# A change to a kernel

A Trainium2 kernel in raw Bass. Each change is traced through the code before it is run; then its result is given, and at the end why.

## The inputs

From the reference program:

~~~python
D_MODEL = 1024
BATCH = 1
SEQ = 256
DEPTH = 1
PLE_DIM = 256
EPS = 1e-6
SSD_HEADS = 16
SSD_HEAD_DIM = 64
SSD_INNER = SSD_HEADS * SSD_HEAD_DIM
SSD_GROUPS = 2
SSD_STATE = 64
SSD_CONV = 4
SSD_CHUNK = 128
SSD_CONV_CH = SSD_INNER + 2 * SSD_GROUPS * SSD_STATE
ATT_HEADS = 16
ATT_HEAD_DIM = 64
ATT_INNER = ATT_HEADS * ATT_HEAD_DIM
MOBA_BLOCK = 256
MOBA_TOPK = 3
MOBA_QCHUNK = 16
ROPE_THETA = 10000.0
IN_SPLITS = (SSD_INNER, SSD_CONV_CH, SSD_HEADS, ATT_INNER, ATT_INNER, ATT_INNER, D_MODEL, D_MODEL)
IN_WIDTH = 7440
N_GROUPS = 4
EXPERTS_PER_GROUP = 8
TOPK_IN_GROUP = 2
D_EXPERT = 256
CHUNK = 64
HEAD_SIZE = 64
D_RWKV = D_MODEL
N_RWKV_HEADS = D_RWKV // HEAD_SIZE
D_CONV = D_MODEL
CONV_WIDTH = 31
D_DECAY_LORA = 64
D_AAA_LORA = 64
D_GATE_LORA = 128
D_FF = 4 * D_MODEL
N_BRANCHES = 2
RMS_EPS = 1e-6
LN_EPS = 1e-5
GN_EPS = 64e-5
DECAY_OFFSET = 0.5
COL_RKV = 3 * D_RWKV
COL_GLU = 2 * D_CONV
COL_GATE = N_BRANCHES * D_MODEL
_drawn_inputs = setup_inputs
def setup_inputs(seed=0):
    out = dict(first_inputs(seed))
    for name, value in second_inputs(seed + 1).items():
        if name != "x":
            out[name + "_2"] = value
    return out
def setup_inputs(seed=0):
    import zlib
    import numpy as np
    out = dict(_drawn_inputs(seed))
    spreads = {}
    factors = {'b_router_group': 8.0,
     'b_router_expert': 3.037,
     'ple_norm_w': 5.988,
     'b_gate_2': 3.402,
     'aaa_a0_2': 4.016,
     'k_k_2': 47.617,
     'k_a_2': 3.591,
     'ln_x_g_2': 4.08,
     'ln_x_b_2': 8.0,
     'conv_b_2': 4.31,
     'conv_ln_g_2': 3.192,
     'conv_ln_b_2': 8.0,
     'norm_ff_g_2': 3.181}
    for name, (base, spread) in spreads.items():
        noise = np.random.default_rng([zlib.crc32(name.encode()), seed]).standard_normal(out[name].shape)
        drawn = base * np.exp(spread * noise) if base else spread * noise
        out[name] = __import__('jax').numpy.asarray(drawn.astype(out[name].dtype))
    for name, factor in factors.items():
        out[name] = (out[name] * factor).astype(out[name].dtype)
    return out
~~~

## The kernel

This version passes the check below. Parts that the changes do not touch are left out, as marked.

~~~python
import math
from contextlib import ExitStack
import numpy as np
import concourse.bass as bass
from concourse import mybir
F32 = mybir.dt.float32
F32R = mybir.dt.float32r
I32 = mybir.dt.int32
ALU = mybir.AluOpType
ACT = mybir.ActivationFunctionType
AX = mybir.AxisListType
ds = bass.ds
P = 128
SEQ = 256
NT = SEQ // P
D = 1024
KC = D // P
# ... lines 18 to 22 left out
TW = 512
QF = 2 * TW
RING = 4
MOE_RING = 12
PROJ_RING = 6
C_Z, C_XBC, C_DT, C_Q, C_K, C_V, C_GS, C_GA = 0, 1024, 2304, 2320, 3344, 4368, 5392, 6416
NH, DH = 16, 64
# ... lines 30 to 36 left out
Q_MOE = Q_OUT + 8
N_EXP = 32
DE = 256
Q_PLE = Q_MOE + 6 * N_EXP
Q_GATE = Q_PLE
Q_IN2 = Q_GATE + 8
# ... lines 43 to 53 left out
        at = sum(x.shape[1] for x in parts)
# ... lines 55 to 84 left out
        self.eng, self.sem, self.base, self.n = eng, sem, 0, 0
    def mark(self, ins):
        ins.then_inc(self.sem, 1)
        self.n += 1
    def settle(self):
        self.eng.wait_ge(self.sem, self.base + self.n)
    def step(self, ins):
        self.mark(ins)
        self.settle()
# ... lines 94 to 100 left out
class Again:
    def __init__(self, sem, before):
        self.sem, self.before = sem, before
    def at(self, n):
        return self.sem, self.before + n
# ... lines 106 to 119 left out
def at_turn(counts, n, i, per):
    if not per:
# ... lines 122 to 131 stand in the diff
        def sb(name, shape, dt=F32):
            return ctx.enter_context(nc.sbuf_tensor(name, shape, dt))
# ... lines 134 to 136 left out
        whi = sb("whi", [P, RING, QF], F32R)
        wlo = sb("wlo", [P, RING, QF], F32R)
        const = sb("const", [P, N_CONST])
        cols = sb("cols", [P, len(NORMS), KC])
        mul = sb("mul", [P, 3, KC])
        xres = sb("xres", [P, NT, D])
        t0h = sb("t0h", [P, KC, SEQ], F32R)
        t0l = sb("t0l", [P, KC, SEQ], F32R)
        t1h = sb("t1h", [P, 4, SEQ], F32R)
        t1l = sb("t1l", [P, 4, SEQ], F32R)
        proj_at = nc.sbuf_base
        proj = sb("proj", [P, NT, IN_W])
        WORK = 14320
# ... lines 150 to 155 stand in the diff
            return const[:, a:b]
        ident = con("ident")
        def carve(at, *shape):
            n = int(np.prod(shape))
            assert at + n <= WORK, (at, n)
            v = work[:, at:at + n]
            if len(shape) == 1:
                return v
            names = "abcd"[:len(shape)]
            return v.rearrange(f"p ({' '.join(names)}) -> p {' '.join(names)}", **dict(zip(names, shape)))
        def rounded_over(base, name, at, *shape):
            return nc.alloc_sbuf_tensor_at(name, [P, *shape], F32R, offset=base + 4 * at)
# ... lines 168 to 175 left out
        hi_ready = sem("hi_ready")
        lo_by_pool = sem("lo_by_pool")
        lo_by_dve = sem("lo_by_dve")
        quarter_done = sem("quarter_done")
        consts_loaded = sem("consts_loaded")
        x_loaded, early_ready = sem("x_loaded"), sem("early_ready")
        vec_loaded = sem("vec_loaded")
# ... lines 183 to 197 left out
        def wait_low(eng, n, i=0, per=0):
            if Q_MOE - 2 <= n < Q_PLE:
                eng.wait_ge(lo_by_dve, LOW_DONE[n] + per * i)
            else:
                eng.wait_ge(lo_by_dve if split_by_vector(n) else lo_by_pool, at_turn(LOW_DONE, n, i, per))
        def load(sp, n, pairs, i=0, per=0):
# ... lines 204 to 208 left out
        def split_high(act, n, i=0, per=0, width=QF):
            s = n % RING
            full, loaded = raw_event(n)
            act.wait_ge(full, at_turn(RAW_DONE, n, i, per) + loaded)
            wait_from(act, quarter_done, n - RING + 1 + per * i)
            nc.scalar.activation(whi[:, s, 0:width], raw_of(n)[:, 0:width], ACT.Copy).then_inc(hi_ready, 1)
# ... lines 215 to 220 left out
        def times(dst, hi, lo, wh, wl, first, last):
            nc.tensor.matmul(dst, hi, wh, start=first, stop=False)
            nc.tensor.matmul(dst, hi, wl, start=False, stop=False)
            return nc.tensor.matmul(dst, lo, wh, start=False, stop=last)
        def pair_view(buf, n, width):
            return buf[:, n % RING, 0:2 * width].rearrange("p (k n) -> p k n", k=2)
        def wide_quarter(pe, n, q, dst, hi, lo, width=TW, i=0, per=0, begun=False):
# ... lines 228 to 246 left out
        def load_square(sp, n, w, quarters=range(8), order="(k p) n -> p k n"):
            v = w.rearrange(order, k=KC)
            for j in quarters:
                c, q, m = j // 4, j % 4, n + j
                load(sp, m, [(pair_view(raw, m, TW), v[:, 2 * q:2 * q + 2, c * TW:(c + 1) * TW])])
        def square_product(pe, n, hi, lo, waits, turn=None):
            for s, v in waits:
                pe.wait_ge(s, v)
            for c in range(2):
                for q in range(4):
                    if turn is not None and c == 0:
                        pe.wait_ge(*turn.done(2 * q + 2))
                    wide_quarter(pe, n + 4 * c + q, q, bank[2 * c:2 * c + 2], hi, lo)
# ... lines 260 to 272 left out
            def done(self, chunks=KC):
                return self.low, self.chunks + chunks
# ... lines 275 to 286 left out
            def act(self, act, used, chunks=range(KC)):
                wait_from(act, quarter_done, used)
                for k in chunks:
                    if k % 2 == 0:
                        act.wait_ge(*self.written(k // 2 + 1))
                    scale = 1.0 if self.gain is None else self.gain[:, k:k + 1]
                    nc.scalar.activation(self.hi[:, k, :], self.part(k), ACT.Copy if self.gain is None else ACT.Identity,
                                         scale=scale).then_inc(self.high, 1)
# ... lines 295 to 320 left out
            def ready(self, tiles=NT):
                return self.normed, NT * self.scaled_before + tiles
            def act_table(self, act):
                nc.scalar.activation(early[:, self.before:self.before + 1],
                                     ident[:, 0:1] if self.before else early[:, 0:1], ACT.Sqrt)
            def act_squares(self, act, part, ready):
                f = slice(part * D // self.parts, (part + 1) * D // self.parts)
                for t in range(NT):
                    act.wait_ge(*ready(t))
                    at = NT * part + t
                    nc.scalar.activation(self.xn[:, t, f], self.src[:, t, f], ACT.Square,
                                         accum_out=self.stat[:, at:at + 1]).then_inc(self.squared, 1)
            def act_root(self, act):
                act.wait_ge(self.mean, self.before + 1)
                nc.scalar.activation(self.stat[:, 0:NT], self.stat[:, 0:NT], ACT.Sqrt).then_inc(self.root, 1)
            def act(self, act, ready):
                self.act_table(act)
                for part in range(self.parts):
                    self.act_squares(act, part, lambda t: ready(part, t))
                self.act_root(act)
# ... lines 341 to 351 left out
            def dve_factor(self, dve, order):
                self.dve_mean(dve, order)
                self.dve_inverse(dve, order)
            def dve_mean(self, dve, order):
                dve.wait_ge(self.squared, self.all_squared)
                if self.parts == 2:
                    order.step(nc.vector.tensor_tensor(self.stat[:, 0:NT], self.stat[:, 0:NT], self.stat[:, NT:2 * NT],
                                                       ALU.add))
                nc.vector.tensor_scalar(self.stat[:, 0:NT], self.stat[:, 0:NT], 1.0 / D, EPS,
                                        ALU.mult, ALU.add).then_inc(self.mean, 1)
            def dve_inverse(self, dve, order):
                dve.wait_ge(self.root, self.before + 1)
                order.step(nc.vector.reciprocal(self.stat[:, 0:NT], self.stat[:, 0:NT]))
        def gain(name):
            return cols[:, NORMS.index(name), :]
        def chunk_gain(name):
            return cols[:, len(BY_ROW) + BY_CHUNK.index(name), :]
        xn = carve(0, NT, D)
        stat = tiny(0, 8)
# ... lines 371 to 390 left out
        ecum = tiny(298, NT, 16)
# ... lines 392 to 397 stand in the diff
        conv_done, conv_active = sem("conv_done"), sem("conv_active")
# ... lines 399 to 422 left out
        sin_arg, sin_done = sem("sin_arg"), sem("sin_done")
# ... lines 424 to 437 left out
        def sp_block1(sp):
            v = A["x"][0].rearrange("(t p) n -> p t n", p=P)
            sp.dma_start(xres[:, :, 0:TW], v[:, :, 0:TW]).then_inc(x_loaded, 16)
            for p, j in enumerate(TILES1):
                for q in range(4):
                    n = Q_IN + 4 * p + q
                    load(sp, n, [(pair_view(raw, n, IN_TW), in_views(q, j))])
                    if n == Q_IN:
                        sp.dma_start(xres[:, :, TW:D], v[:, :, TW:D]).then_inc(vec_loaded, 16)
            load_square(sp, Q_SSD, A["w_ssd_out"][0])
            load_square(sp, Q_ATT, A["w_attn_out"][0])
            load_square(sp, Q_OUT, A["w_out"][0])
        def row(ap, n):
# ... lines 451 to 457 stand in the diff
            for j, name in enumerate(BY_CHUNK):
                v = A[name] if name == "final_norm_w" else A[name][0]
                act.dma_start(rows[50 + KC * j:50 + KC * (j + 1), :], v.rearrange("(k p) -> k p", k=KC)).then_inc(vec_loaded, 16)
            act.dma_start(rows[0:40, :], A["conv_w"][0].rearrange("w (k p) -> (w k) p", p=P)).then_inc(vec_loaded, 16)
# ... lines 462 to 468 stand in the diff
        def pool_stream(pool):
# ... lines 470 to 487 left out
            with pool.Fori(0, (Q_END - ahead) // 4) as j:
                for q in range(4):
# ... lines 490 to 496 stand in the diff
                wait_from(pe, evac_in, NT * (p - 1))
                for q in range(4):
                    if p == 0:
                        pe.wait_ge(*turn_a.done(2 * q + 2))
# ... lines 501 to 567 left out
                mm = nc.tensor.matmul(bank[6][:, 32 * t + 16:32 * t + 32], con("ones"), dA[:, t, :],
                                      start=True, stop=True)
# ... lines 570 to 619 left out
        def dve_ssd(dve, order):
# ... lines 621 to 627 left out
            for b in range(XCH // 2):
                dve.wait_ge(xbc_turned, b + 1)
                src = bank[4 + b % 4][:, :].rearrange("p (k s) -> p k s", k=2)
# ... lines 631 to 637 stand in the diff
# ... lines 638 to 985 left out
        def lay(at, *shape):
            n = int(np.prod(shape))
            assert at + n <= NT * IN_W
            v = pw[:, at:at + n]
            if len(shape) == 1:
                return v
            names = "abcd"[:len(shape)]
            return v.rearrange(f"p ({' '.join(names)}) -> p {' '.join(names)}", **dict(zip(names, shape)))
# ... lines 994 to 1018 left out
        emb = lay(6600, NT, DE)
        ple = lay(7112, NT, D)
        logit_t = carve(4096, SEQ)[0:36]
# ... lines 1022 to 1028 stand in the diff
        norm_m = RmsNorm(xres, xn, stat, 2)
        eh, el_ = rounded_over(proj_at, "eh", 0, KC, SEQ), rounded_over(proj_at, "el", 2048, KC, SEQ)
        turn_e = Turn(xres, chunk_gain("moe_norm_w"), eh, el_)
# ... lines 1032 to 1036 left out
        e2_arg, e2_done, weights_ready, combed, comb_ready, back_turned, back_ready = (
            sem(s) for s in ("e2_arg", "e2_done", "weights_ready", "combed", "comb_ready", "back_turned", "back_ready"))
# ... lines 1039 to 1046 left out
        def gu_loads(sp, n, e, q, u=0, per=0):
# ... lines 1048 to 1053 left out
        def down_load(sp, n, e, c, u=0, per=0):
# ... lines 1055 to 1089 left out
            act.dma_start(fnw, row(A["final_norm_w"], D)).then_inc(emb_loaded.sem, 16)
        inverse_ready = Again(dec_arg, 1)
        def act_router(act):
# ... lines 1093 to 1110 left out
            for t in range(NT):
                nc.scalar.activation(by_chunk(xn[:, t, :]), in_rows(xres[:, t, :]), ACT.Copy,
                                     scale=stat[:, t:t + 1]).then_inc(norm_m.normed, 1)
# ... lines 1114 to 1121 left out
        def act_ple_half(act, h):
            for t in range(NT):
                act.wait_ge(*ple_done.at(2 * h + t + 1))
                nc.scalar.copy(ple[:, t, 512 * h:512 * h + 512], bank[PLE_BANK[h][t]][:, :]).then_inc(ple_copied, 1)
        def act_gather_half(act, b):
# ... lines 1127 to 1133 stand in the diff
                                      w_emb[:, k, 512 * h:512 * h + 512], start=k == 0, stop=k == 1)
            mm.then_inc(ple_done.sem, 1)
        def pe_router(pe):
            def logits(chunks):
                for k in chunks:
                    pe.wait_ge(*turn_e.done(k + 1))
# ... lines 1140 to 1159 left out
            nc.tensor.matmul(bank[2][:, NG:2 * NG], con("ones"), one_g[:, 0, :], start=False, stop=True,
                             skip_group_check=True)
            nc.tensor.matmul(bank[2][:, 2 * NG:4 * NG], con("ones"), one_g.rearrange("p t g -> p (t g)"), start=True,
                             stop=True).then_inc(ranked, 1)
# ... lines 1164 to 1287 left out
        def act_gather(act, J, par):
            act.wait_ge(xg_raw, 2 * J + 2)
            nc.scalar.activation(t0h[:, :, par * P:(par + 1) * P], xgf, ACT.Copy).then_inc(xg_high, 1)
        def dve_gather_low(dve, J, par):
            dve.wait_ge(xg_high, J + 1)
            s = slice(par * P, (par + 1) * P)
            nc.vector.tensor_tensor(t0l[:, :, s], xgf, t0h[:, :, s].bitcast(F32), ALU.subtract).then_inc(xg_low, 1)
        def pe_experts(pe):
            pe.wait_ge(zeroed, 1)
            def gate_up(n, q, E, e_par, par, u, per):
                if q == 0:
                    pe.wait_ge(hid_ready, E + 1)
                wait_low(pe, n, u, per)
                s = n % RING
                wh, wl = (w[:, s, :].rearrange("p (a k n) -> p a k n", a=2, k=2) for w in (whi, wlo))
                dst = bank[e_par][:, :].rearrange("p (a n) -> p a n", a=2)
                r = slice(par * P, (par + 1) * P)
                for kk in range(2):
                    k = 2 * q + kk
                    mm = times(dst, t0h[:, k, r], t0l[:, k, r], wh[:, :, kk, :], wl[:, :, kk, :], k == 0, k == KC - 1)
                mm.then_inc(quarter_done, 1)
            def turn_hidden(E, e_par):
                pe.wait_ge(hid_ready, E + 3)
                for c in range(2):
                    tr = nc.tensor.transpose(bank[2][:, c * P:(c + 1) * P],
                                             hid[e_par].rearrange("p (f c) -> p f c", c=2)[:, :, c], ident)
                tr.then_inc(hid_turned, 1)
            def down(n, c, E, e_par, u, per, first=False, last=False):
                if c == 0:
                    pe.wait_ge(hid_low, E + 1)
                wait_low(pe, n, u, per)
                s = n % RING
                for h in range(2):
                    f = slice(512 * h, 512 * h + 512)
                    hh, hl = t1h[:, 2 * e_par + c, 0:P], t1l[:, 2 * e_par + c, 0:P]
                    nc.tensor.matmul(bank[4 + h][:, :], hh, whi[:, s, f], start=first, stop=False, skip_group_check=True)
                    nc.tensor.matmul(bank[4 + h][:, :], hh, wlo[:, s, f], start=False, stop=False, skip_group_check=True)
                    mm = nc.tensor.matmul(bank[4 + h][:, :], hl, whi[:, s, f], start=False, stop=last,
                                          skip_group_check=True)
                mm.then_inc(quarter_done, 1)
            def block(J, E, b, m, i=0, per=0, first=False, last=False):
                for q in range(4):
                    if not (isinstance(E, int) and E == N_EXP - 1):
                        gate_up(m + q, q, E + 1, 1 - b, (J + last) % 2, i, per)
# ... lines 1332 to 1347 left out
            for J in range(NG):
# ... lines 1349 to 1360 left out
                block(J, EG * J + 6, 0, n + 36)
# ... lines 1362 to 1372 stand in the diff
            for z in range(4):
# ... lines 1374 to 1418 left out
        def dve_experts(dve):
# ... lines 1420 to 1454 left out
            for J in range(NG):
# ... lines 1456 to 1463 left out
                    dve_gather_low(dve, J + 1, (J + 1) % 2)
# ... lines 1465 to 1471 stand in the diff
            eng.wait_ge(flag_ready, 1)
            return eng.value_load(flag[0:1, 0:1], min_val=0, max_val=1)
        def sp_overflow(sp):
            with sp.If(overflowing(sp) == 1):
# ... lines 1476 to 1479 left out
                with sp.Fori(0, EG) as e:
                    sp.wait_ge(ov["zeroed"], e + 1)
                    for j, name in enumerate(("w_exp_gate", "w_exp_up")):
                        v = A[name][0].rearrange("g e (p k) n -> p (g e) k n", k=KC)[:, ds(g * EG + e, 1), :, :]
                        sp.dma_start(over_gu[:, :, DE * j:DE * j + DE].unsqueeze(1), v).then_inc(ov["loaded"], 16)
                    v = A["w_exp_down"][0].rearrange("g e (p k) n -> p (g e) k n", k=2)[:, ds(g * EG + e, 1), :, :]
# ... lines 1486 to 1492 stand in the diff
# ... lines 1493 to 1511 left out
                for z in range(4):
                    t, h = z // 2, z % 2
# ... lines 1514 to 1521 stand in the diff
                    act.wait_ge(ov["up"], e + 1)
                    nc.scalar.activation(sg[0], bank[0][:, 0:DE], ACT.Silu).then_inc(ov["silu"], 1)
        def dve_overflow(dve):
# ... lines 1525 to 1546 left out
# ... lines 1547 to 1588 stand in the diff
        hT = lay(0, KC, SEQ)
        lora_lerp = lay(2048, KC, SEQ)
# ... lines 1591 to 1596 left out
        gate_bias = gates[0:1, 1, :]
# ... lines 1598 to 1600 left out
        lora_in = carve(6384, KC, SEQ)
# ... lines 1602 to 1604 left out
# ... lines 1605 to 1612 stand in the diff
# ... lines 1613 to 1616 left out
        taps2_turned = Again(taps_turned, 2)
        taps2_ready = Again(taps_ready, 2)
        conv2_done = Again(conv_done, XCH)
        c_var = sem("c_var")
        c_back = Again(x_back, 2 * NT)
        c_copied = Again(ple_copied, 4)
        c_mean = Again(y_mean, 1)
        c_squared = Again(y_squared, 2 * NT)
        c_root = Again(y_root, 1)
# ... lines 1626 to 1631 left out
        xw_ready, lora_mid, lora_ones = (
            sem(s) for s in ("xw_ready", "lora_mid", "lora_ones"))
# ... lines 1634 to 1641 left out
# ... lines 1642 to 1648 stand in the diff
                    load(sp, n, [(pair_view(raw, n, TW), v[:, 2 * q:2 * q + 2, c * TW:(c + 1) * TW])])
            load_square(sp, Q_CONV, A["w_conv_proj_2"][0], order="(p k) n -> p k n")
# ... lines 1651 to 1665 left out
# ... lines 1666 to 1677 stand in the diff
            ld(g2, A["gate_g2_2"][0])
            ld(kk_row, row(A["k_k_2"][0], D))
# ... lines 1680 to 1687 left out
# ... lines 1688 to 1695 stand in the diff
                for q in range(4):
                    if p >= GATES2 and q == 0:
# ... lines 1698 to 1704 stand in the diff
# ... lines 1705 to 1713 left out
            def first_chunks():
                pe.wait_ge(*lora_loaded.at(N_LORA))
                for j in range(2):
                    tr = nc.tensor.transpose(bank[6][:, j * P:(j + 1) * P], rows2[:, j, :], ident)
# ... lines 1718 to 1724 stand in the diff
            pe.wait_ge(xw_ready, 2)
# ... lines 1726 to 1763 left out
# ... lines 1764 to 1773 stand in the diff
                act.dma_start(rowbuf[p % 2], row(A["mu_rkv_2"][0][(p - RKV2) * TW:(p - RKV2 + 1) * TW], TW)
# ... lines 1775 to 1794 stand in the diff
                    act.dma_start(s[1:SPREAD + 1, :, :], rkv[0:SPREAD, :, f]).then_inc(shift_loaded[p % 2], 16)
                    act.dma_start(s[SPREAD + 1:P, :, :], rkv[SPREAD:P - 1, :, f]).then_inc(shift_loaded[p % 2], 16)
                    act.dma_start(s[0:1, 1, :], rkv[P - 1:P, 0, f]).then_inc(shift_loaded[p % 2], 16)
# ... lines 1798 to 1843 left out
        def shift(dve, order, p):
# ... lines 1845 to 1854 left out
            if p < GATES2 - 2:
# ... lines 1856 to 1870 stand in the diff
            for j, c in enumerate((slice(0, 64), slice(64, P), slice(P, 2 * P))):
                order.mark(nc.vector.tensor_tensor(lora_lerp[:, :, c], lora_in[:, :, c],
# ... lines 1873 to 1878 stand in the diff
                for t in range(NT):
                    nc.vector.tensor_tensor(glu[:, t, f], glu[:, t, f], glu[:, t, g], ALU.mult).then_inc(glu_ready.sem, 1)
# ... lines 1881 to 1968 left out
                                         bias=gain("conv_ln_b_2")[:, k:k + 1]).then_inc(c_active.sem, 1)
# ... lines 1970 to 2320 left out
        def act_heads(act):
# ... lines 2322 to 2391 left out
            def first():
                copy_ar(0, 0)
                act.wait_ge(kk_squared, 1)
                copy_bk(0)
                split_high(act, Q_CONV + 3)
                for t in range(NT):
                    nc.scalar.activation(gates[:, t, 3 * TW:4 * TW], bank[2 + t][:, :], ACT.Sigmoid).then_inc(evac2.sem, 1)
                for q in range(4, 8):
                    split_high(act, Q_CONV + q)
                split_high(act, Q_RWKV)
                step(0, 0, tail=False)
# ... lines 2403 to 2406 left out
            def last():
# ... lines 2408 to 2642 left out
        mixed2 = Again(mixed, 4)
# ... lines 2644 to 2747 left out
        def act_out2(act):
# ... lines 2749 to 2795 left out
            for t in range(NT):
# ... lines 2797 to 2804 left out
                nc.scalar.activation(xres[:, t, 0:TW], weighed[:, t, 0:TW], ACT.Copy,
                                     scale=last_stat[:, t, 0:1]).then_inc(scaled_left.sem, 1)
        def dve_out2(dve, order):
            for c in range(2):
                dve.wait_ge(quarter_done, Q_RWKV + c + 7)
                for t in range(NT):
                    o = merged2[:, t, c * TW:(c + 1) * TW]
                    order.step(nc.vector.tensor_tensor(o, o, bank[2 * c + t][:, :], ALU.mult))
                    nc.vector.tensor_tensor(o, o, gates[:, t, D + c * TW:D + (c + 1) * TW], ALU.add).then_inc(merged2_ready.sem, 1)
            turn_o.dve(dve)
            for c in range(2):
# ... lines 2816 to 2822 stand in the diff
            nc.vector.tensor_copy(stat[:, 2:4], stat[:, 0:2]).then_inc(factor_ready.sem, 1)
# ... lines 2824 to 2928 left out
~~~

## The check

Each version is built for the chip and then run in the instruction-level simulator with its race detector on. The run must end, and the outputs must be finite and agree with the reference within bounds. A version can fail by a data race, a semaphore race, a deadlock, NaN or inf, wrong values, a read of memory that it has not written, or a refusal by the build. The simulator fills memory that was never written with NaN and refuses most reads of bytes that still belong to an earlier tile.

## Change 1, to the kernel above

~~~diff
--- before.py
+++ after.py
@@ -122,10 +122,10 @@
         return counts[n]
     span = JOB if per < JOB and JOB % per == 0 and n + JOB < Q_PLE and n >= Q_MOE - PROJ_RING else per
     return counts[n] + (counts[n + span] - counts[n]) * per // span * i
-BY_ROW = ["attn_norm_w", "moe_norm_w", "ple_norm_w", "norm_mix_g_2", "conv_ln_g_2", "conv_ln_b_2"]
-BY_CHUNK = ["ssd_norm_w", "norm_ff_g_2", "moe_norm_w"]
+BY_ROW = ["attn_norm_w", "moe_norm_w", "conv_ln_g_2", "conv_ln_b_2"]
+BY_CHUNK = ["ssd_norm_w", "norm_ff_g_2", "moe_norm_w", "ple_norm_w", "norm_mix_g_2", "final_norm_w"]
 NORMS = BY_ROW + BY_CHUNK
-TURNED = 50 + KC * len(BY_CHUNK)
+TURNED = 50 + KC * len(BY_CHUNK) + 3 * KC
 def build(nc, A, out):
     ctx = ExitStack()
     with ctx:
@@ -150,6 +150,7 @@
         work_at = nc.sbuf_base
         work = sb("work", [P, WORK])
         small = sb("small", [P, 360])
+        factors = sb("factors", [P, 16])
         bank = [ctx.enter_context(nc.psum_tensor(f"bank{b}", [P, 512], F32)) for b in range(8)]
         def con(name):
             a, b = CONST[name]
@@ -392,6 +393,7 @@
         edec = tiny(330, 16)
         acum = dif[:, 0, 0, 0:64].rearrange("p (t a h) -> p t a h", t=NT, a=2)
         rows = carve(13470, P)
+        first_rows = carve(13598, P)[0:KC]
         cum = carve(13598, NT, 2, 16)
         xbc_turned, xbc_copied = sem("xbc_turned"), sem("xbc_copied")
         taps_turned, taps_ready = sem("taps_turned"), sem("taps_ready")
@@ -451,7 +453,7 @@
             return ap.rearrange("(a n) -> a n", a=1).to_broadcast([P, n])
         def act_loads(act):
             act.dma_start(const[:, 0:P], A["const"][:, 0:P]).then_inc(consts_loaded, 16)
-            act.dma_start(rows[96:96 + KC, :], A[NORMS[0]][0].rearrange("(k p) -> k p", k=KC)).then_inc(consts_loaded, 16)
+            act.dma_start(first_rows, A[NORMS[0]][0].rearrange("(k p) -> k p", k=KC)).then_inc(consts_loaded, 16)
         def act_vectors(act):
             for j, name in enumerate(BY_ROW[1:]):
                 act.dma_start(cols[:, 1 + j, :], A[name][0].rearrange("(p k) -> p k", k=KC)).then_inc(vec_loaded, 16)
@@ -462,7 +464,8 @@
             act.dma_start(rows[40:50, :], A["conv_b"][0].rearrange("(k p) -> k p", p=P)).then_inc(vec_loaded, 16)
             for dst, name in ((dtb, "dt_bias"), (alog, "a_log"), (dsk, "d_skip")):
                 act.dma_start(dst, row(A[name][0], NH)).then_inc(vec_loaded, 16)
-            act.dma_start(mul[:, :, :], A["mu_lora_2"][0].rearrange("a (p k) -> p a k", k=KC)).then_inc(vec_loaded, 16)
+            act.dma_start(rows[TURNED - 3 * KC:TURNED, :], A["mu_lora_2"][0].rearrange("a (k p) -> (a k) p", p=P)
+                          ).then_inc(vec_loaded, 16)
             with nc.allow_non_contiguous_dma(reason="256 positions, one per partition"):
                 act.dma_start(posi[:, :], A["positions"][0].rearrange("(t p) -> p t", p=P)).then_inc(pos_loaded, 16)
         N_VEC = 16 * (len(NORMS) + 6)
@@ -490,7 +493,7 @@
                     split_low(pool, ahead + q, j, 4)
         def pe_in(pe):
             pe.wait_ge(consts_loaded, 32)
-            nc.tensor.transpose(bank[0][:, 0:KC], rows[96:96 + KC, :], ident[96:96 + KC, 96:96 + KC]).then_inc(taps_turned, 1)
+            nc.tensor.transpose(bank[0][:, 0:KC], first_rows, ident[0:KC, 0:KC]).then_inc(taps_turned, 1)
             turn_a.pe(pe, [(x_loaded, 16)], (0, 1))
             turn_a.pe(pe, [(vec_loaded, 16)], (2, 3))
             def tile(p):
@@ -631,7 +634,10 @@
                 nc.vector.tensor_copy(xbcT[:, 2 * b:2 * b + 2, PAD:PAD + SEQ], src).then_inc(xbc_copied, 1)
             dve.wait_ge(taps_turned, 2)
             order.mark(nc.vector.tensor_copy(cols[:, len(BY_ROW):len(NORMS), :].rearrange("p a k -> p (a k)"),
-                                             bank[5][:, 50:TURNED]))
+                                             bank[5][:, 50:TURNED - 3 * KC]))
+            order.step(nc.vector.tensor_copy(mul[:, :, :].rearrange("p a k -> p (a k)"), bank[5][:, TURNED - 3 * KC:TURNED]))
+            order.mark(nc.vector.tensor_tensor(chunk_gain("norm_mix_g_2"), chunk_gain("norm_mix_g_2"),
+                                               chunk_gain("final_norm_w"), ALU.mult))
             nc.vector.tensor_copy(cwT, bank[5][:, 0:50]).then_inc(taps_ready, 1)
             dve.wait_ge(xbc_copied, XCH // 2)
             dve.wait_ge(taps_ready, 2)
@@ -1022,7 +1028,7 @@
         emb_t = carve(4352, 2, SEQ)
         w_emb = lay(10184, 2, D)
         fnw = lay(9160, D)
-        sgate = lay(10184, NT, D)
+        sgate = carve(0, NT, D)
         emb_turned, emb_copied, ple_copied = (sem(s) for s in ("emb_turned", "emb_copied", "ple_copied"))
         emb_loaded = Again(pos_loaded, 16)
         ple_done = Again(z_active, NT)
@@ -1127,7 +1133,7 @@
             act.wait_ge(xg_raw, b + 1)
             ready = half_high.sem if b == 0 else xg_high
             nc.scalar.activation(t0h[:, 4 * b:4 * b + 4, 0:P], xgf[:, 4 * b:4 * b + 4, :], ACT.Copy).then_inc(ready, 1)
-        PLE_BANK = ((4, 5), (2, 1))
+        PLE_BANK = ((0, 1), (6, 7))
         def pe_ple_unit(pe, h, t):
             for k in range(2):
                 mm = nc.tensor.matmul(bank[PLE_BANK[h][t]][:, :], emb_t[:, k, t * P:(t + 1) * P],
@@ -1362,11 +1368,10 @@
                 if J < NG - 1:
                     pe.wait_ge(xg_low, J + 2)
                 block(J, EG * J + 7, 1, n + 42, last=True)
+            pe.wait_ge(emb_copied, 1)
+            pe_ple_unit(pe, 0, 0)
             pe_scatter(pe, NG)
-            pe.wait_ge(emb_copied, 1)
-            for h in range(2):
-                for t in range(NT):
-                    pe_ple_unit(pe, h, t)
+            pe_ple_unit(pe, 0, 1)
         def pe_scatter(pe, J):
             pe.wait_ge(ysum_ready, 2 * J)
             pe.wait_ge(xg_raw, 2 * min(J + 1, NG))
@@ -1465,7 +1470,7 @@
                 block(J, 7, 1, n + 42)
             group_done(NG - 1)
             dve_scatter(dve, NG)
-        over_gu = lay(10184, KC, 2 * DE)
+        over_gu = carve(4864, KC, 2 * DE)
         over_d = carve(2048, 2, D)
         over_hT = lay(14280, 2, P)
         def overflowing(eng):
@@ -1486,7 +1491,7 @@
                     sp.dma_start(over_d.unsqueeze(1), v).then_inc(ov["loaded"], 16)
         def pe_overflow(pe):
             with pe.If(overflowing(pe) == 1):
-                pe.wait_ge(ple_copied, 4)
+                pe.wait_ge(ple_copied, 2)
                 pe.wait_ge(x_added, 4 * NG)
                 pe_gather(NG)
                 pe.wait_ge(xg_low, JOBS)
@@ -1514,8 +1519,7 @@
                     nc.tensor.matmul(bank[(3, 6, 7, 1)[z]][:, :], back[:, NG, t, :], ysum[:, 512 * h:512 * h + 512],
                                      start=True, stop=True).then_inc(ov["scattered"], 1)
         def act_overflow(act):
-            for h in range(2):
-                act_ple_half(act, h)
+            act_ple_half(act, 0)
             with act.If(overflowing(act) == 1):
                 act_gather(act, NG, 0)
                 with act.Fori(0, EG) as e:
@@ -1547,42 +1551,71 @@
             dve.wait_ge(x_added, 4 * NG)
             nc.vector.tensor_copy(flagf, flag[:, :]).then_inc(experts_added, 1)
         experts_added = sem("experts_added")
-        norm_p = RmsNorm(xres, xn, stat)
-        turn_p = Turn(xn, gain("ple_norm_w"), t0h, t0l)
-        norm_f = RmsNorm(xres, xn, stat, 2)
+        ph, pl = rounded_over(work_at, "ph", 4864, KC, SEQ), rounded_over(work_at, "pl", 6912, KC, SEQ)
+        norm_p = RmsNorm(xres, xn, factors[:, 0:4], scales=False)
+        turn_p = Turn(xres, chunk_gain("ple_norm_w"), ph, pl)
+        norm_f = RmsNorm(xres, lay(12232, NT, D), factors[:, 4:8], 2, scales=False)
+        norm_g = RmsNorm(xres, lay(4096, NT, D), factors[:, 8:12], scales=False)
+        turn_g = Turn(xres, chunk_gain("norm_mix_g_2"), t0h, t0l)
+        in2_scale, in2_inverse = factors[:, 12:14], factors[:, 14:16]
+        p_factor, in2_factor = Again(sin_arg, 1), Again(e2_arg, 1)
+        weighed_ready, scale_row_ready = Again(weights_ready, 1), Again(comb_ready, 1)
+        scales_turned = Again(combed, 1)
         gated, gate_used = sem("gated"), sem("gate_used")
         def sp_ple(sp):
-            load_square(sp, Q_GATE, A["w_ple_gate"][0], order="(p k) n -> p k n")
+            load_square(sp, Q_GATE, A["w_ple_gate"][0])
         def pe_ple(pe):
-            turn_p.pe(pe, [norm_p.ready()])
-            square_product(pe, Q_GATE, t0h, t0l, [(ple_copied, 4)], turn_p)
+            turn_p.pe(pe, [(experts_added, 1)])
+            pe.wait_ge(ple_copied, 2)
+            for q in range(4):
+                pe.wait_ge(*turn_p.done(2 * q + 2))
+                wide_quarter(pe, Q_GATE + q, q, bank[0:2], ph, pl)
+            for q in range(4):
+                if q == 3:
+                    turn_g.pe(pe, [(gate_used, 2)], (0, 1))
+                wide_quarter(pe, Q_GATE + 4 + q, q, bank[2:4], ph, pl)
+            for t in range(NT):
+                pe_ple_unit(pe, 1, t)
         def act_ple(act):
             for q in range(2):
                 split_high(act, Q_GATE + q)
+            turn_p.act(act, 0)
+            split_high(act, Q_GATE + 2)
             norm_p.act(act, lambda part, t: (experts_added, 1))
-            turn_p.act(act, Q_PLE)
-            for q in range(2, 8):
+            for q in range(3, 6):
                 split_high(act, Q_GATE + q)
-            for h in range(2):
+            act.wait_ge(*p_factor.at(1))
+            def gate(h):
                 act.wait_ge(quarter_done, Q_GATE + 4 * h + 4)
                 for t in range(NT):
                     nc.scalar.activation(sgate[:, t, 512 * h:512 * h + 512], bank[2 * h + t][:, :],
-                                         ACT.Sigmoid).then_inc(gated, 1)
+                                         ACT.Sigmoid, scale=norm_p.stat[:, t:t + 1]).then_inc(gated, 1)
+            gate(0)
+            split_high(act, Q_GATE + 6)
+            norm_f.act_squares(act, 0, lambda t: (gate_used, t + 1))
+            split_high(act, Q_GATE + 7)
+            turn_g.act(act, 0, range(4))
+            for q in range(2):
+                split_high(act, Q_IN2 + q)
+            gate(1)
+            split_high(act, Q_IN2 + 2)
+        def dve_ple(dve, order):
+            turn_p.dve(dve)
+            norm_p.dve_mean(dve, order)
+            dve.wait_ge(norm_p.root, norm_p.before + 1)
+            nc.vector.reciprocal(norm_p.stat[:, 0:NT], norm_p.stat[:, 0:NT]).then_inc(p_factor.sem, 1)
+            dve.wait_ge(ple_copied, 2)
+            for h in range(2):
                 if h:
-                    norm_f.act_table(act)
-                norm_f.act_squares(act, h, lambda t: (gate_used, NT * h + t + 1))
-            norm_f.act_root(act)
-        def dve_ple(dve, order):
-            norm_p.dve(dve, order)
-            turn_p.dve(dve)
-            for h in range(2):
+                    turn_g.dve(dve, range(4))
                 for t in range(NT):
                     dve.wait_ge(gated, 2 * h + t + 1)
                     f = slice(512 * h, 512 * h + 512)
-                    order.step(nc.vector.tensor_tensor(sgate[:, t, f], sgate[:, t, f], ple[:, t, f], ALU.mult))
-                    nc.vector.tensor_tensor(xres[:, t, f], xres[:, t, f], sgate[:, t, f], ALU.add).then_inc(gate_used, 1)
-            dve.wait_ge(*emb_loaded.at(48))
-            norm_f.dve(dve, order, fnw)
+                    if h:
+                        dve.wait_ge(*ple_done.at(2 * h + t + 1))
+                    o = bank[PLE_BANK[h][t]][:, :]
+                    order.step(nc.vector.tensor_tensor(o, sgate[:, t, f], o if h else ple[:, t, f], ALU.mult))
+                    nc.vector.tensor_tensor(xres[:, t, f], xres[:, t, f], o, ALU.add).then_inc(gate_used, 1)
         rkv = lay(0, NT, 3 * D)
         glu = lay(6144, NT, 2 * D)
         gates = lay(10240, NT, 2 * D)
@@ -1605,8 +1638,7 @@
         rowbuf = [carve(11248 + 512 * b, TW) for b in range(2)]
         gT, g2 = lay(14592, SEQ), carve(12272, D)
         st2 = tiny(0, 16)
-        norm_g = RmsNorm(xres, xn, stat)
-        turn_g = Turn(xn, gain("norm_mix_g_2"), t0h, t0l)
+        scale_row = gates[0:1, 0, 3 * TW:4 * TW]
         row_loaded, shift_loaded = ([sem(f"{n}{b}") for b in range(2)] for n in ("row_loaded", "shift_loaded"))
         row_used = sem("row_used")
         evac2 = Again(evac_in, NT * IN_T)
@@ -1642,7 +1674,7 @@
         CONV_SETS = ((0, 1, 2, 3), (4, 5, 6))
         CONV_FIRST, CONV_NEXT = (12, 8, 4), 6
         def sp_in2(sp):
-            v = A["w_in_2"][0].rearrange("(p k) n -> p k n", k=KC)
+            v = A["w_in_2"][0].rearrange("(k p) n -> p k n", k=KC)
             for p, c in enumerate(TILES2):
                 for q in range(4):
                     n = Q_IN2 + 4 * p + q
@@ -1666,12 +1698,12 @@
             load_square(sp, Q_OUT2, A["w_out_2"][0])
         RWKV_TILES = [(q, c) for q in range(4) for c in range(2)]
         def lora_loads(act):
-            act.wait_ge(*norm_f.ready())
+            act.wait_ge(quarter_done, Q_GATE + 8)
             def ld(dst, src):
                 act.dma_start(dst, src).then_inc(lora_loaded.sem, 16)
-            ld(lora_in[:, :, 0:64], A["decay_w1_2"][0].rearrange("(p k) n -> p k n", k=KC))
-            ld(lora_in[:, :, 64:P], A["aaa_a1_2"][0].rearrange("(p k) n -> p k n", k=KC))
-            ld(lora_in[:, :, P:2 * P], A["gate_g1_2"][0].rearrange("(p k) n -> p k n", k=KC))
+            ld(lora_in[:, :, 0:64], A["decay_w1_2"][0].rearrange("(k p) n -> p k n", k=KC))
+            ld(lora_in[:, :, 64:P], A["aaa_a1_2"][0].rearrange("(k p) n -> p k n", k=KC))
+            ld(lora_in[:, :, P:2 * P], A["gate_g1_2"][0].rearrange("(k p) n -> p k n", k=KC))
             for dst, w, b in ((w2, "decay_w2_2", "decay_w0_2"), (a2, "aaa_a2_2", "aaa_a0_2")):
                 ld(dst[0:64, :], A[w][0])
                 ld(dst[64:65, :], A[b])
@@ -1688,8 +1720,16 @@
         def partial(c):
             return bank[6 + c % 4 // 2][:, (c % 2) * SEQ:(c % 2) * SEQ + SEQ]
         def pe_in2(pe):
-            turn_g.pe(pe, [norm_g.ready(), (gate_used, 4)])
-            pe.wait_ge(*turn_g.done())
+            def turn_scales():
+                pe.wait_ge(*in2_factor.at(1))
+                for j in range(4):
+                    mm = nc.tensor.matmul(bank[7][0:1, j * P:(j + 1) * P], factors[:, 12 + j:13 + j], ident, start=True,
+                                          stop=True)
+                mm.then_inc(scales_turned.sem, 1)
+            def spread_scale():
+                pe.wait_ge(*scale_row_ready.at(1))
+                nc.tensor.matmul(bank[7][:, 0:SEQ], con("ones")[0:1, :], scale_row[:, 0:SEQ], start=True, stop=True
+                                 ).then_inc(scales_turned.sem, 1)
             def tile(p, between=None):
                 wait_from(pe, *evac2.at(NT * (p - 1)))
                 dst = bank[2 * (p % 2):2 * (p % 2) + 2]
@@ -1698,7 +1738,12 @@
                         pe.wait_ge(*lora_loaded.at(N_LORA))
                         f = slice((p - GATES2) * TW, (p - GATES2 + 1) * TW)
                         for t in range(NT):
-                            nc.tensor.matmul(dst[t][:, :], con("ones")[0:1, :], gate_bias[:, f], start=True, stop=False)
+                            nc.tensor.matmul(dst[t][:, :], scale_row[:, SEQ + t * P:SEQ + (t + 1) * P], gate_bias[:, f],
+                                             start=True, stop=False)
+                    if p == 0:
+                        if q == 1:
+                            turn_g.pe(pe, [(gate_used, 4)], (2, 3))
+                        pe.wait_ge(*turn_g.done(2 * q + 2))
                     wide_quarter(pe, Q_IN2 + 4 * p + q, q, dst, t0h, t0l, begun=p >= GATES2)
                     if between is not None and q == 1:
                         between()
@@ -1718,7 +1763,9 @@
                 tr.then_inc(taps2_turned.sem, 1)
                 turn_u(0)
             tile(0)
+            turn_scales()
             tile(1)
+            spread_scale()
             tile(2, first_chunks)
             tile(3)
             pe.wait_ge(*u_copied.at(2))
@@ -1764,10 +1811,13 @@
             pe_conv(pe)
             tile(13)
         def act_in2(act):
-            for q in range(4):
-                split_high(act, Q_IN2 + q)
-            norm_g.act(act, lambda part, t: norm_f.ready(t + 1))
-            turn_g.act(act, Q_IN2)
+            norm_f.act_table(act)
+            norm_f.act_squares(act, 1, lambda t: (gate_used, NT + t + 1))
+            turn_g.act(act, 0, range(4, 8))
+            split_high(act, Q_IN2 + 3)
+            norm_f.act_root(act)
+            norm_g.act_squares(act, 0, lambda t: weighed_ready.at(t + 1))
+            norm_g.act_root(act)
             lora_loads(act)
             def mu_load(p):
                 wait_from(act, row_used, p - RKV2 - 1)
@@ -1775,20 +1825,24 @@
                               ).then_inc(row_loaded[p % 2], 16)
             def evac(p):
                 act.wait_ge(quarter_done, Q_IN2 + 4 * p + 4)
+                if p == 0:
+                    act.wait_ge(*in2_factor.at(1))
                 b = 2 * (p % 2)
                 if p < RKV2:
                     f = slice((p // 2) * TW + (p % 2) * D, (p // 2) * TW + (p % 2) * D + TW)
                     for t in range(NT):
-                        nc.scalar.activation(glu[:, t, f], bank[b + t][:, :], ACT.Sigmoid if p % 2 else ACT.Copy
-                                             ).then_inc(evac2.sem, 1)
+                        nc.scalar.activation(glu[:, t, f], bank[b + t][:, :], ACT.Sigmoid if p % 2 else ACT.Copy,
+                                             scale=in2_scale[:, t:t + 1]).then_inc(evac2.sem, 1)
                 elif p >= GATES2:
                     f = slice((p - GATES2) * TW, (p - GATES2 + 1) * TW)
                     for t in range(NT):
-                        nc.scalar.activation(gates[:, t, f], bank[b + t][:, :], ACT.Sigmoid).then_inc(evac2.sem, 1)
+                        nc.scalar.activation(gates[:, t, f], bank[b + t][:, :], ACT.Sigmoid,
+                                             scale=in2_scale[:, t:t + 1]).then_inc(evac2.sem, 1)
                 else:
                     f = slice((p - RKV2) * TW, (p - RKV2 + 1) * TW)
                     for t in range(NT):
-                        nc.scalar.copy(rkv[:, t, f], bank[b + t][:, :]).then_inc(evac2.sem, 1)
+                        nc.scalar.activation(rkv[:, t, f], bank[b + t][:, :], ACT.Copy, scale=in2_scale[:, t:t + 1]
+                                             ).then_inc(evac2.sem, 1)
                     wait_from(act, shift_done, p - RKV2 - 1)
                     act.wait_ge(*evac2.at(NT * (p + 1)))
                     s = shifted[p % 2]
@@ -1856,15 +1910,26 @@
                 dve.wait_ge(shift_done, p - RKV2 + 1)
                 order.mark(nc.vector.memset(s[0:1, 0, :], 0.0))
         def dve_in2(dve, order):
-            norm_g.dve(dve, order)
-            turn_g.dve(dve)
-            dve.wait_ge(*norm_g.ready())
+            norm_f.dve_mean(dve, order)
+            turn_g.dve(dve, range(4, 8))
             dve.wait_ge(*turn_g.written())
+            dve.wait_ge(*emb_loaded.at(48))
+            for t in range(NT):
+                nc.vector.tensor_tensor(xres[:, t, :], xres[:, t, :], fnw, ALU.mult).then_inc(weighed_ready.sem, 1)
+            norm_f.dve_inverse(dve, order)
+            f_inverse, g_sum = norm_f.stat[:, 0:NT], norm_g.stat[:, 0:NT]
+            dve.wait_ge(norm_g.squared, norm_g.all_squared)
+            for _ in range(2):
+                order.step(nc.vector.tensor_tensor(g_sum, g_sum, f_inverse, ALU.mult))
+            norm_g.dve_factor(dve, order)
+            order.step(nc.vector.tensor_tensor(in2_scale, g_sum, f_inverse, ALU.mult))
+            nc.vector.reciprocal(in2_inverse, in2_scale).then_inc(in2_factor.sem, 1)
+            dve.wait_ge(gate_used, 4)
             order.mark(nc.vector.memset(uT[:, :, 0:H2], 0.0))
             for b in range(2):
                 order.mark(nc.vector.memset(shifted[b][0:1, 0, :], 0.0))
             dve.wait_ge(*turn_g.done())
-            nc.vector.tensor_tensor(hT, t0h[:, :, :].bitcast(F32), t0l[:, :, :].bitcast(F32), ALU.add).then_inc(xw_ready, 1)
+            order.mark(nc.vector.tensor_tensor(hT, t0h[:, :, :].bitcast(F32), t0l[:, :, :].bitcast(F32), ALU.add))
             for buf in (dT, aT):
                 nc.vector.memset(buf[64:65, :], 1.0).then_inc(lora_ones, 1)
             dve.wait_ge(*lora_loaded.at(N_LORA))
@@ -1873,6 +1938,11 @@
                                                    mul[:, j, :].unsqueeze(2).to_broadcast([P, KC, c.stop - c.start]), ALU.mult))
             order.settle()
             nc.vector.tensor_tensor(lora_in, lora_in, lora_lerp, ALU.subtract).then_inc(xw_ready, 1)
+            dve.wait_ge(*scales_turned.at(1))
+            nc.vector.tensor_copy(scale_row, bank[7][0:1, :]).then_inc(scale_row_ready.sem, 1)
+            dve.wait_ge(*scales_turned.at(2))
+            nc.vector.tensor_tensor(hT, hT, bank[7][:, 0:SEQ].unsqueeze(1).to_broadcast([P, KC, SEQ]), ALU.mult
+                                    ).then_inc(xw_ready, 1)
             def gate_glu(j):
                 dve.wait_ge(*evac2.at(NT * (2 * j + 2)))
                 f, g = slice(j * TW, (j + 1) * TW), slice(D + j * TW, D + (j + 1) * TW)
@@ -2816,7 +2886,8 @@
                 dve.wait_ge(quarter_done, Q_OUT2 + 4 * c + 4)
                 for t in range(NT):
                     o = xres[:, t, c * TW:(c + 1) * TW]
-                    nc.vector.tensor_tensor(o, o, bank[2 * c + t][:, :], ALU.add).then_inc(mixed2.sem, 1)
+                    nc.vector.scalar_tensor_tensor(out=o, in0=o, scalar=norm_f.stat[:, t:t + 1], in1=bank[2 * c + t][:, :],
+                                                   op0=ALU.mult, op1=ALU.add).then_inc(mixed2.sem, 1)
                 if c == 0:
                     turn_f.dve(dve, range(4))
             norm_2.dve_factor(dve, order)
~~~

### Trace

1. The hunks in order.
 - NORMS: `BY_ROW` 4, `BY_CHUNK` 6, `TURNED` = 50+48+24 = 122.
 - New SBUF `factors` [P,16].
 - `first_rows` at work 13598, replacing `rows[96:104]`; `mul` now loads through `rows[98:122]`.
 - PE's first transpose takes `first_rows`.
 - DVE copies bank 5 into `cols` and `mul`, and multiplies two gains.
 - `sgate` moves to work 0; `PLE_BANK` becomes (0,1),(6,7).
 - Two PLE units stand around the last scatter; `over_gu` goes to work 4864; `ple_copied` waits become 2.
 - PLE is rewritten: `ph`/`pl`, `norm_p`, `norm_f`, `norm_g` on `factors`, unscaled turns, reused semaphores.
 - `scale_row` is new; `w_in_2` and the LoRA weights load as `(k p)`.
 - `pe_in2`: `turn_scales`, `spread_scale`, inverse scale on the gate bias.
 - `act_in2`: `evac` multiplies by `in2_scale`.
 - `dve_in2`: weighing, factors, scaled `hT`.
 - `dve_out2`: residual times `norm_f.stat`.

2. Do the vector loads add up? `N_VEC` = 16*(10+6), 16 transfers. Issued: 3 from `BY_ROW[1:]`, 6 chunk vectors, `conv_w`, `conv_b`, three head rows, `mul`, and the right half of x: 16. Row ranges are 0:40, 40:50, 50:98 and 98:122, all distinct. `bank[5][:, 50:TURNED - 3 * KC]` is 48 columns for 6*8 values, and `mul` takes 24. The second copy is an `order.step`, which settles the first marked copy too, before the gain product reads `cols`. The transpose of `rows` itself is left out. `first_rows` has 8 partitions from 0 and `ident[0:KC, 0:KC]` matches.

3. Is the feature order consistent? `turn_p` and `turn_g` read `xres` directly with chunk gains, as `turn_e` does. `load_square` defaults to `(k p)`, and `w_in_2` and the three LoRA weights are `(k p)`. `mul` is loaded as `(a k) p`. They agree.

4. PLE on PE and ACT: can it lock? ACT splits Q_GATE+0, +1, turns, then splits +2 to +5; +5 needs `quarter_done` Q_GATE+2, reachable from the earlier splits. `gate(0)` needs Q_GATE+4. PE reaches `q == 3` of the right half after +6, which ACT splits after `gate(0)`. PE then waits `gate_used` 2, from DVE after `gated` 2. ACT waits the same for its squares, splits +7, and takes `turn_g` chunks 0 to 3. `gate(1)` waits Q_GATE+8, whose split precedes it. DVE for h=1 waits `ple_done` 3 and 4, which PE gives after that product. No cycle in the printed lines.

5. Banks 0 and 1 for the left PLE half: PE waits `ple_copied` 2 before the gate product. DVE writes product `o` into bank t only after `gated` t+1, so ACT has read it. PE's `tile(0)` writes those banks after turns that waited for `gate_used`. A PSUM fp32 output with at most one PSUM input is legal for VectorE by the Trainium skill's PSUM page. Does the final scatter touch bank 0 or 1 between the two units? Its banks are left out; this stays open.

6. `over_gu` at work 4864..8960, `over_d` 2048..4096 and `emb_t` 4352..4864 do not meet, and `w_emb` at lay 10184 now survives the overflow branch for the right half. Other MoE tenants of work are left out.

7. Squares: `norm_f` writes lay 12232..14280, which covers `gate_bias` (12288..14336, partition 0). `lora_loads` comes on ACT after `norm_f.act_root`, which waits for `mean`, itself after `squared`. Closed. `lora_in` (6384..8432) covers parts of `ph`/`pl`; the wait on `quarter_done` Q_GATE+8 closes it.

8. The factor arithmetic. With x the residual and w the final weight, `norm_f` gives f = 1/rms(x). DVE overwrites `xres` with x*w after `turn_g.written()` and after both squares. The sum of (x*w)^2 is multiplied by f twice, then the root and reciprocal give g. `in2_scale` = g*f, and the turned data are x*w*norm_mix_g. A raw product in PSUM must therefore be multiplied by g*f on evacuation. `dve_out2` multiplies x*w by f: right.

9. `turn_scales` puts two scales and two inverses in bank 7, partition 0, 512 columns. DVE copies them to `scale_row`, lay 11776..12288, partly inside `w_emb`; PE's last read of `w_emb` precedes `turn_scales` on PE, and completion reaches DVE through `scales_turned`. `spread_scale` writes bank 7 after `scale_row_ready`, so after DVE's read. `hT` is multiplied once and then raises `xw_ready` to 2, which PE awaits. For deadlock: PE waits for `in2_factor` after tile 0, whose four quarters ACT has already split before the root; DVE's chain needs only ACT. It closes.

10. Gate bias: PE starts the bank with inverse scale times bias, then adds the raw product. Evacuation by `in2_scale` restores bias plus projection. So every gate tile, p = `GATES2` onward, must be evacuated with `scale=in2_scale`.

11. Are all tiles evacuated through `evac`? Widths: glu 2048, rkv 3072, gates 2048 columns, in tiles of 512, give 4+6+4 = 14 tiles, p = 0..13. `pe_in2` ends in `tile(13)`, whose destination is `bank[2 * (13 % 2):...]`, banks 2 and 3, and whose columns are `3 * TW:4 * TW`. `act_heads.first()` holds `nc.scalar.activation(gates[:, t, 3 * TW:4 * TW], bank[2 + t][:, :], ACT.Sigmoid).then_inc(evac2.sem, 1)`. That is exactly tile 13, raising `evac2`, with no scale. No hunk touches this line; the diff goes from `dve_in2` to `dve_out2`.

12. Could the unscaled value be what is wanted? PE's loop puts inverse scale times bias in that bank for p = 13 as well, and `t0h`/`t0l` are unnormalised. The line takes sigmoid((projection+bias)/(g*f)). Since g*f is about 1/(rms(x)*rms(x*w*f)), it equals 1 only where the residual rows happen to have unit rms. After SSD, attention, experts and PLE are added, that is not so in general, and `b_gate_2` is enlarged by 3.402, so the argument matters. Columns 1536..2047 of `gates` are a half of the second gate, which `dve_out2` uses as `gates[:, t, D + c * TW:...]` at c=1. The values stay finite because sigmoid is bounded.

13. Is that evacuation ordered? `split_high(act, Q_CONV + 3)` before it waits for `quarter_done` Q_CONV, so if the conv quarters follow the tiles, tile 13 is finished, with its reads of `scale_row` and `gate_bias`. No race there.

14. Weighing: the printed waits close the semaphore and ordering questions tested, apart from left-out scatter banks, work tenants and totals of reused semaphores. The certain fault is the last gate tile, evacuated without `in2_scale` on every schedule. The forecast is finite but wrong outputs.

Verdict before the run: it gives wrong values (chance of passing: 5 in 100).

### Result

The version deadlocked.

~~~text
DeadlockException: Deadlock detected!
simulate(): machine quiescent with 15 timeline(s) still parked — deadlock:
  The program has branches, so an instruction said to be still to come may never run.
  Core 0: DVE is stuck at I-5664 (TensorTensor, kernel.py:2061): ple_copied (Sem177) is 6 and must be >= 8. Everything found on this core that adds to it has run; ACT I-3239 (Activation, kernel.py:2018) is the last in program order.
  Core 0: PE is stuck at I-10858 (EventSemaphore, just before kernel.py:285): y_normed (Sem156) is 4 and must be
~~~

## Trying a fix

DVE waits for `ple_copied` 8 and finds 6 with every increment run; the PE entry, `y_normed` 4, is cut and is likely a consequence. Before the change both halves in `act_overflow` gave `ple_copied` 4, so `c_copied = Again(ple_copied, 4)` was right. The change leaves `act_ple_half(act, 0)`, which gives NT = 2. Four later copies bring 6, while `c_copied.at(4)` asks for 8; the hunk in `act_overflow` set this off. The base must be 2; padding the count with empty increments would cure nothing better. The same kind of slip, a user not moved to the new form, is the tile of steps 11 and 12: `act_heads.first()` evacuates tile 13 without `in2_scale`. It needs the scale that `evac` gives the other gate tiles.

~~~diff
--- before.py
+++ after.py
@@ -1652,5 +1652,5 @@
         c_var = sem("c_var")
         c_back = Again(x_back, 2 * NT)
-        c_copied = Again(ple_copied, 4)
+        c_copied = Again(ple_copied, 2)
         c_mean = Again(y_mean, 1)
         c_squared = Again(y_squared, 2 * NT)
@@ -2466,5 +2466,6 @@
                 split_high(act, Q_CONV + 3)
                 for t in range(NT):
-                    nc.scalar.activation(gates[:, t, 3 * TW:4 * TW], bank[2 + t][:, :], ACT.Sigmoid).then_inc(evac2.sem, 1)
+                    nc.scalar.activation(gates[:, t, 3 * TW:4 * TW], bank[2 + t][:, :], ACT.Sigmoid,
+                                         scale=in2_scale[:, t:t + 1]).then_inc(evac2.sem, 1)
                 for q in range(4, 8):
                     split_high(act, Q_CONV + q)
~~~

With base 2 the fourth copy reaches exactly 2+4 = 6. Tile 13 gets the same factor as tiles 10 to 12; ACT has already waited for `in2_factor` at tile 0, and no printed line rewrites `factors[:, 12:14]`. The risk lies in left-out lines: another base on `ple_copied`, or on a semaphore that the change reuses, could show next. Both edits follow the printed counts, so a pass is likelier than not. Chance of passing: 80 in 100.

The patched version passed the check.

The run confirms the two edits together: base 2 and the scaled tile 13. Neither was run alone, nor was the patched version run on a chip. The patch cures the deadlock, adds no wait and gives up no part of the change. That four later copies exist, and that the stuck wait is `c_copied.at(4)`, was read from the message and the offset; those lines are left out.

## Why change 1 failed

The rule comes from the code: `Again.at(n)` returns `self.before + n`, so the offset of a reused semaphore must equal the increments made before it. In the kernel before the change, the two passes of `for h in range(2)` in `act_overflow` supplied the four increments that the offset counts; the change removes the second pass, and two of them with it. The chip has no other source for those increments either, so its DVE would wait for ever too. A chip was not run.

The second fault has its own rule. PE starts each gate tile with the inverse scale times the bias and adds an unnormalised product, so each evacuation must multiply by `in2_scale`, in `evac` or outside it. Before the change the turned rows were already normalised and the bias entered through `con("ones")`, so a plain sigmoid was right.

The trace in hindsight. Step 14 went wrong: it set aside "totals of reused semaphores" as left out. For `ple_copied` the offset and the increments before it were printed. Steps 1 and 5 handled the waits that become 2, but neither asked who else uses the semaphore. `act_ple_half`, the removed loop and `c_copied = Again(ple_copied, 4)` show 2 against 4 before the run.

Steps 10 and 11 found a second fault, which the patched version mends too. It is a value fault by the arithmetic of the gate bias, and the deadlock came before outputs could be compared. Its effect alone was not run.

Step 12's condition is loose. With g*f about 1/rms(x*w), leaving out EPS, the factor is 1 where the weighted rows have unit rms, not where the residual rows do. Step 7 says that the squares' range "covers `gate_bias`"; the ranges 12232..14280 and 12288..14336 only overlap. Step 9 is loose where it says that DVE's chain needs only ACT: `dve.wait_ge(*turn_g.written())` also needs PE's turns, and `emb_loaded` needs DMAs. PE issues those turns before or within `tile(0)`, ahead of `turn_scales`, so they close no cycle.

To carry over. When a change adds or removes increments on a semaphore that is used again through a fixed offset such as `Again(ple_copied, 4)`, recount the earlier increments and find every such offset, not only the waits that the diff edits.
